# A change to a kernel

A Trainium2 kernel in raw Bass. Each change is traced through the code before it is run; then its result is given, and at the end why.

## The inputs

From the reference program:

~~~python
D_MODEL = 2048
BATCH = 1
SEQ = 256
DEPTH = 1
CHUNK = 64
PLE_DIM = 256
EPS = 1e-6
ATT_HEAD_DIM = 64
ATT_WIDTH = D_MODEL // 2
ATT_HEADS = ATT_WIDTH // ATT_HEAD_DIM
BAND_CHUNKS = 9
MAX_REL_DIST = 256
GLA_HEADS = 4
GLA_WIDTH = D_MODEL // 2
GLA_DV = GLA_WIDTH // GLA_HEADS
GLA_KEY_WIDTH = GLA_WIDTH // 2
GLA_DK = GLA_KEY_WIDTH // GLA_HEADS
GLA_GATE_RANK = 16
GLA_GATE_TAU = 16.0
MIX_WIDTH = ATT_WIDTH + GLA_WIDTH
IN_SPLITS = (ATT_WIDTH, ATT_WIDTH, ATT_WIDTH,
             GLA_KEY_WIDTH, GLA_KEY_WIDTH,
             GLA_WIDTH, GLA_WIDTH,
             GLA_GATE_RANK)
IN_PROJ_WIDTH = sum(IN_SPLITS)
D_FF = 5632
CONV_WIDTH = 3
HEAD_DIM = 64
A_Q_HEADS = 16
A_KV_HEADS = 4
A_GROUP = A_Q_HEADS // A_KV_HEADS
WINDOW = 128
B_HEADS = 16
BLOCK = 128
D_FF_2 = ((8 * D_MODEL // 3 + 255) // 256) * 256
A_Q_W = A_Q_HEADS * HEAD_DIM
A_KV_W = A_KV_HEADS * HEAD_DIM
B_W = B_HEADS * HEAD_DIM
IN_WIDTH = sum(IN_SPLITS_2)
_drawn_inputs = setup_inputs
def setup_inputs(seed=0):
    out = dict(first_inputs(seed))
    for name, value in second_inputs(seed + 1).items():
        if name != "x":
            out[name + "_2"] = value
    return out
def setup_inputs(seed=0):
    import zlib
    import numpy as np
    out = dict(_drawn_inputs(seed))
    spreads = {}
    factors = {'b_ffn_conv': 3.537,
     'norm_ple_w': 6.219,
     'norm_mix_g_2': 5.25,
     'sink_logits_2': 34.841,
     'norm_ffn_g_2': 4.071,
     'norm_final_g_2': 7.633}
    for name, (base, spread) in spreads.items():
        noise = np.random.default_rng([zlib.crc32(name.encode()), seed]).standard_normal(out[name].shape)
        drawn = base * np.exp(spread * noise) if base else spread * noise
        out[name] = __import__('jax').numpy.asarray(drawn.astype(out[name].dtype))
    for name, factor in factors.items():
        out[name] = (out[name] * factor).astype(out[name].dtype)
    return out
~~~

## The kernel

This version passes the check below. Parts that the changes do not touch are left out, as marked.

~~~python
from collections import namedtuple
from contextlib import ExitStack
import concourse.bass as bass
from concourse import mybir
F32 = mybir.dt.float32
F32R = mybir.dt.float32r
ACT = mybir.ActivationFunctionType
ALU = mybir.AluOpType
AXX = mybir.AxisListType.X
P = 128
T = 256
TB = T // P
D = 2048
KT = D // P
# ... lines 15 to 19 left out
HEADS = 16
PAIRS = HEADS // 2
# ... lines 22 to 25 left out
GLA_DV = 256
# ... lines 27 to 38 left out
FKT = FF // P
# ... lines 40 to 46 left out
C_OUT1 = C_IN1 + GATE1 // NT * 8
C_UP1 = C_OUT1 + D // NT * 8
C_DOWN1 = C_UP1 + 2 * FF // NT * 8
C_PROJ = C_DOWN1
C_PLE = C_PROJ + D // NT
C_IN2 = C_PLE + D // NT * 8
C_BR = C_IN2 + 8704 // NT * 8
C_OUT2 = C_BR + D // NT * 8
C_UP2 = C_OUT2 + D // NT * 8
# ... lines 56 to 68 left out
G_Y1 = G_X1 + 8
G_F1 = G_Y1 + 4
G_P = G_F1 + 8
G_PLE = G_P + 1
G_X2 = G_PLE + 8
G_M2 = G_X2 + 8
G_F2 = G_M2 + 8
X_PLE, X_NORM = 0, 4
N_IN1, N_F1, N_PLE, N_END1, N_IN2, N_F2, N_END2 = range(7)
# ... lines 78 to 95 left out
def landed(n):
    return sum(2 if m < C_OUT1 and (m - C_IN1) // 8 in QK_TILES else 1 for m in range(n % RING, n + 1, RING))
# ... lines 98 to 103 left out
Quad = namedtuple("Quad", "n half step j seven entry loads reused slots emptied rounded summed split opens ends")
def quads(stages, slots, between):
    made, loads = [], [0] * ENTRIES
    multiplied, rounded, summed, split = DOWN1[:4]
    for first_half, orders, at_end in stages:
        if made:
            multiplied, rounded, summed, split = [n + more for n, more in zip((multiplied, rounded, summed, split), between)]
        filled, at, behind = [0] * slots, FIRST_SLOT, [0] * ENTRIES
        for half, order in enumerate(orders):
            sevens = [i for i, (_, seven) in enumerate(order) if seven]
            for i, (j, seven) in enumerate(order):
# ... lines 115 to 131 left out
                made.append(Quad(len(made), first_half + half, i, j, seven, e, loads[e], behind[e], places, emptied,
                                 rounded, summed, split, i == group[0], i == group[-1]))
                behind[e] = split + 1
# ... lines 135 to 141 left out
    sevens, eights = iter(sevens), iter(eights)
# ... lines 143 to 180 left out
OUT_SEVENS, PLE_SEVENS = 2, 2
OUT_MERGES, PLE_MERGES = 8, 8
OUT1 = Counts(0, 0, 0, 0, 0, 0)
DOWN1 = behind_counts(OUT1, OUT_SEVENS, OUT_MERGES)
ACT_STEPS = 10
SLOTS, FIRST_SLOT, ENTRIES = 15, 4, 3
# ... lines 187 to 191 left out
UP_BETWEEN = [sum(n) for n in zip(out_counts(PLE_SEVENS), out_counts(OUT_SEVENS), UP_COUNTS)]
QUADS = quads(((0, ORDERS[0], True), (2, ORDERS[1], False)), SLOTS, UP_BETWEEN)
QUADS1, QUADS2 = QUADS[:2 * PER_HALF], QUADS[2 * PER_HALF:]
LAST = QUADS1[-1]
PLE = Counts(multiplied_by(LAST.n), LAST.rounded + 1, LAST.summed, LAST.split + 1, DOWN1.copied + 2, DOWN1.merged + 16)
OUT2 = behind_counts(PLE, PLE_SEVENS, PLE_MERGES)
UP_USED, UP_ROUNDED, UP_SUMMED, UP_SPLIT, UP_COPIED, UP_MERGED = behind_counts(OUT2, OUT_SEVENS, OUT_MERGES)
# ... lines 199 to 208 left out
def two_blocks_kernel(nc, x, p, norm_mix_w, w_in, rel_bias, w_gate_up, b_gate, gla_norm_w, w_out, norm_ffn_w,
# ... lines 210 to 212 left out
    with ctx:
# ... lines 214 to 236 left out
        A = sb("A", [P, KT, 2, T], F32R)
        AH, AL = A[:, :, 0, :], A[:, :, 1, :]
# ... lines 239 to 249 left out
        base = place[0] + (-place[0]) % 512
# ... lines 251 to 285 left out
        gnw = sb("gnw", [P, GLA_DV // P], at=o2 + 32000)
        QT1 = sb("QT1", [P, PAIRS, T], at=o1)
        KT1 = sb("KT1", [P, PAIRS, T], at=o2)
# ... lines 289 to 295 left out
        ZH = sb("ZH", [P, KT, T], F32R, at=o1)
        ZL = sb("ZL", [P, KT, T], F32R, at=o2)
# ... lines 298 to 310 left out
        SR = sb("SR", [P, 2, 7 * P], at=tail)
# ... lines 312 to 328 left out
        ASH = sb("ASH", [P, 2, 4 * P], F32R, at=base + (FKT + 32) * T * 4)
        ASL = sb("ASL", [P, 2, 4 * P], F32R, at=base + 32 * T * 4)
        ASF = sb("ASF", [P, 2, 4 * P], at=base + 32 * T * 4)
# ... lines 332 to 343 left out
        buffers1 = out_buffers("out1", OUT_SEVENS, base + 8192, (base + 28672, o2 + 16384), base + 16384, o2 + 24576, base)
        buffers_ple = out_buffers("ple", PLE_SEVENS, base + 28672, (free2, free2 + 8192), free2 + 16384, free2 + 22528,
                                  free2 + 28672)
        ple_gate = sb("ple_gate", [P, TB, NT], at=o3 + 4096)
        buffers2 = out_buffers("out2", OUT_SEVENS, free2, (base + (FKT + 36) * T * 4, free2 + TB * 2 * D * 4), tail,
# ... lines 349 to 362 left out
        QT2 = sb("QT2", [P, PAIRS, T], at=stationary + 16384)
# ... lines 364 to 375 left out
        QK3 = sb("QK3", [P, PAIRS, 2, T], at=stationary + 16384)
# ... lines 377 to 388 left out
        MH = sb("MH", [P, KT, T], F32R, at=base)
        ML = sb("ML", [P, KT, T], F32R, at=base + 16384)
# ... lines 391 to 398 left out
        turned, turned_hi, turned_lo = sem("turned"), sem("turned_hi"), sem("turned_lo")
# ... lines 400 to 430 left out
        o_full, o_hi, o_lo = sem("o_full"), sem("o_hi"), sem("o_lo")
# ... lines 432 to 450 left out
        q_hi, q_sum, q_lo, q_used = sem("q_hi"), sem("q_sum"), sem("q_lo"), sem("q_used")
# ... lines 452 to 457 left out
        def gain(w, kt):
            return gnw[:, kt % 2:kt % 2 + 1] if w is gnw else nw[:, w, kt:kt + 1]
# ... lines 460 to 499 left out
        def _(sp):
# ... lines 501 to 552 left out
            out_weights(w_out, C_OUT1, OUT1, OUT_SEVENS)
# ... lines 554 to 578 left out
            for q in QUADS1:
# ... lines 580 to 585 left out
                if q.half == 1 and q.step == 12:
# ... lines 587 to 595 left out
            out_weights(w_ple_gate, C_PLE, PLE, PLE_SEVENS)
# ... lines 597 to 600 left out
            out_weights(w_out2, C_OUT2, OUT2, OUT_SEVENS)
# ... lines 602 to 712 left out
        def _(pe):
            def chunk(H, L, kt, base, j, a, first, last, it=None, per=0, into=acc):
# ... lines 715 to 717 left out
                for k in range(CHUNK_KT):
                    if n < 2:
                        pe.wait_ge(*((first_lo, n + 1), (lo_done, n + 1))[k])
                    if n == 0:
                        pe.wait_ge(*((first_xlo, 1), (turned_lo, 1))[k])
                    for tb in range(TB):
# ... lines 724 to 726 left out
                        pe.matmul(o, H[:, kt + k, cols], WH[:, s, k], start=begin, stop=False)
                        pe.matmul(o, H[:, kt + k, cols], WL[:, s, k], start=False, stop=False)
                        mm = pe.matmul(o, L[:, kt + k, cols], WH[:, s, k], start=False, stop=end)
                mm.then_inc(chunk_used, 1)
            def tile(H, L, nk, base, j0, a, count, it=None, per=0, each=1, kt0=0, between=None, groups=None, into=acc):
                if into is acc:
                    pe.wait_ge(acc_free[a], count if it is None else count + each * it)
                for q in range(nk // CHUNK_KT):
                    if groups is not None and base + j0 + q:
                        pe.wait_ge(turned_lo, groups + kt0 // 2 + q + 1)
                    chunk(H, L, kt0 + CHUNK_KT * q, base, j0 + q, a, q == 0, q == nk // CHUNK_KT - 1, it, per, into)
                    if between is not None:
                        between(q)
            def turn(src, group, gs, ready=None, every=False):
                for g in gs:
# ... lines 742 to 746 left out
                    if n >= 4:
                        pe.wait_ge(turned_lo, n - 3)
# ... lines 749 to 760 left out
            def turned_tile(src, group, H, L, nk, base, a, count, ready=None, ahead=False, also=None):
# ... lines 762 to 770 left out
                tile(H, L, nk, base, 0, a, count, groups=group, between=rest)
            def out_seven(H, L, n, j, k, sevens, closes, o, buffers, free):
                cols, first, last = [slice(tb * P, (tb + 1) * P) for tb in range(TB)], k == 0, k == sevens - 1
                wh, wl, sh, sl = four(WH, n), four(WL, n), buffers.high, buffers.low[k % 2]
# ... lines 775 to 778 left out
                def raw(into, kt, tb, h, l, begin, end):
                    return product(into, H[:, kt, cols[tb]], L[:, kt, cols[tb]], h, l, begin, end)
                def summed(into, m, h, l, begin, end):
                    at = slice(m * P, (m + 1) * P)
                    return product(into, buffers.ah[:, j, at], buffers.al[:, j, at], h, l, begin, end)
# ... lines 784 to 797 left out
            def out_tiles(src, group, H, L, base, count, ready, o, sevens, buffers, banks_read, after):
                order, places = out_order(sevens), out_places(sevens)
                last = [max(i for i, (r, j) in enumerate(order) if r == role and j >= sevens) for role in range(2)]
                turned_tile(src, group, H, L, KT, base, 0, pair(count, 0), ready, True)
                pe.wait_ge(acc_free[1], pair(count, 1))
                for i, (role, j) in enumerate(order):
                    if i in places:
                        out_seven(H, L, base + 8 + i, j, places.index(i), sevens, i == places[-1] and i > last[0], o, buffers,
                                  pair(count, 0) + 1)
                    elif i - 1 not in places:
                        chunk(H, L, 2 * j, base + 8, i, 1 - role, i == 0,
                              (i == last[role] and (role or i > places[-1]), i == last[role]))
                def behind(q):
                    if q == 0:
                        pe.wait_ge(merged, o.merged + banks_read)
                    after(q)
                tile(H, L, KT, base, 24, 1, pair(count, 1) + 1, between=behind)
# ... lines 815 to 870 left out
            tile(AH, AL, KT, C_IN1, 0, 0, A_IN1, groups=G_X1, between=turn_next)
# ... lines 872 to 968 left out
            def band_slot(s):
# ... lines 970 to 973 left out
                if p is not None:
                    if p >= 2:
                        pe.wait_ge(o_lo, p - 1)
# ... lines 977 to 998 left out
            for n in range(1, GATE1 // NT):
                tile(AH, AL, KT, C_IN1 + 8 * n, 0, n % 2, A_IN1 + n // 2,
                     between=lambda q: in1_slot(8 * n + q))
            pe.wait_ge(o_lo, PAIRS)
            out_tiles(y1_cols, G_Y1 - 4, ZH, ZL, C_OUT1, A_OUT1, lambda n: (yg_done, n - 1), OUT1, OUT_SEVENS,
                      buffers1, 8, turn_ahead(x_cols, G_F1, slices_of(A_OUT1), 2, 6))
# ... lines 1005 to 1034 left out
            def last_groups(q):
                if q == 1:
                    turn(x_cols, G_F1, [6, 7], slices_of(A_OUT1))
                if q < 3:
                    pe.wait_ge(turned_lo, G_F1 + 2 * q + 4)
# ... lines 1040 to 1045 left out
            pe.wait_ge(turned_lo, G_F1 + 2)
# ... lines 1047 to 1092 left out
            def free_banks(q):
                if q.half % 2 and q.step == 0:
# ... lines 1095 to 1122 left out
            def projected(n):
# ... lines 1124 to 1128 left out
                pe.wait_ge(turned_lo, G_P + 1)
# ... lines 1130 to 1137 left out
            for n in range(D // NT):
                turn(x_cols, G_PLE, [n], whole_slices(0))
                projected(n)
            out_tiles(x_cols, G_PLE, AH, AL, C_PLE, A_PLE, whole_slices(0), PLE, PLE_SEVENS, buffers_ple, 5,
# ... lines 1142 to 1145 left out
            def turn_window(q):
                if q >= 4:
                    pe.wait_ge((qk_copied, qk_copied_v)[q % 2], PAIRS // 2 + (q - 4) // 2 + 1)
                if q < 4:
                    turn_four(PAIRS + q, lambda b, tb: PQ[:, tb, QA2 + (2 * q + b) * P:QA2 + (2 * q + b + 1) * P], q)
                else:
                    pe.wait_ge(kd_done, 7)
                    turn_four(PAIRS + q,
# ... lines 1154 to 1156 left out
            def window_slot(s):
# ... lines 1158 to 1160 left out
                if p is not None:
                    turn_weights(p, PAIRS + p, PB2, 1)
                p = pair_at(WINDOW_SLOTS, s)
                if p is not None:
                    if p == 0:
                        pe.wait_ge(qk_copied, PAIRS // 2 + 3)
                        pe.wait_ge(qk_copied_v, PAIRS // 2 + 3)
                    if p >= 2:
                        pe.wait_ge(o_lo, PAIRS + p - 1)
                    scores(p, PAIRS + p, QT2, KT2, lambda h: h // GROUP)
# ... lines 1171 to 1175 left out
                if q >= 0:
                    if q in (0, 2):
                        pe.wait_ge(o_lo, 2 * PAIRS - 1 + q // 2)
                    if q >= 4:
                        pe.wait_ge((qk_copied, qk_copied_v)[q % 2], PAIRS // 2 + 3 + (q - 4) // 2 + 1)
                    turn_four(PAIRS + 6 + q,
# ... lines 1182 to 1202 left out
            def stick_slot(s):
# ... lines 1204 to 1207 left out
                if p is not None:
                    pe.wait_ge((qk_copied, qk_copied_v)[p % 2], PAIRS // 2 + 3 + p // 2 + 1)
                    if p >= 2:
                        pe.wait_ge(o_lo, 2 * PAIRS + p - 1)
                    elif p == 0:
                        pe.wait_ge(qk_copied, PAIRS // 2 + 7)
                        pe.wait_ge(qk_copied_v, PAIRS // 2 + 7)
# ... lines 1215 to 1226 left out
            pe.wait_ge(o_lo, 3 * PAIRS)
            tile(AH, AL, KT // 2, C_BR, 0, 0, A_BR[0], into=tp)
            tile(AH, AL, KT // 2, C_BR, 4, 1, A_BR[1], kt0=KT // 2)
            with pe.Fori(1, D // NT - 1) as i:
                tile(AH, AL, KT // 2, C_BR, 0, 0, A_BR[0], i, 8)
                tile(AH, AL, KT // 2, C_BR, 4, 1, A_BR[1], i, 8, kt0=KT // 2)
# ... lines 1233 to 1237 left out
            tile(AH, AL, KT // 2, C_BR + 8 * n, 0, 0, A_BR[0] + n)
            tile(AH, AL, KT // 2, C_BR + 8 * n, 4, 1, A_BR[1] + n, kt0=KT // 2,
                 between=turn_ahead(m_cols, G_M2, slices_merged, 0))
            out_tiles(m_cols, G_M2, MH, ML, C_OUT2, A_OUT2, slices_merged, OUT2, OUT_SEVENS, buffers2, 8,
                      turn_ahead(x_cols, G_F2, slices_of(A_OUT2), 2))
# ... lines 1243 to 1256 left out
            turned_tile(x_cols, G_F2, AH, AL, KT, C_UP2, 0, A_UP2[0], slices_of(A_OUT2), ahead=True)
            tile(AH, AL, KT, C_UP2, 8, 1, A_UP2[1])
            def gate_up_seven(it, i, j, k, opens, ends, closes):
# ... lines 1260 to 1265 left out
                def raw(o, kt, tb, h, l, begin, end):
                    return product(o, AH[:, kt, cols[tb]], AL[:, kt, cols[tb]], h, l, begin, end)
# ... lines 1268 to 1285 left out
            def with_sevens(it):
# ... lines 1287 to 1289 left out
                for i, (a, j) in enumerate(order):
# ... lines 1291 to 1294 left out
                    elif i - 1 not in places:
                        chunk(AH, AL, 2 * j, C_UP2 + 16 * it, i, a, i == 0,
                              (i == last[a] and (a or i > places[-1]), i == last[a]))
                    turn_last(i)
            for it in range(1, FF // NT):
                if UP_SEVENS[it]:
                    with_sevens(it)
                else:
                    tile(AH, AL, KT, C_UP2 + 16 * it, 0, 0, A_UP2[0] + it, between=turn_h(it - 1, it == 1))
                    tile(AH, AL, KT, C_UP2 + 16 * it, 8, 1, A_UP2[1] + it)
# ... lines 1305 to 1307 left out
            for q in QUADS2[:-2]:
                free_banks(q)
                if q.half == 2 and q.step == 2:
# ... lines 1311 to 1314 left out
                else:
                    eight(q, turn_h(FF // NT - 1, False) if q.half == 2 and q.step == 0 else None)
# ... lines 1317 to 1326 left out
        def _(act):
# ... lines 1328 to 1338 left out
            def turn(H, group, gs, w=None):
                for g in gs:
                    n = group + g
                    act.wait_ge(turned, n + 1)
                    if w is None:
                        last = act.activation(H[:, 2 * g:2 * g + 2, :].rearrange("p a t -> p (a t)"), tp[:, n % 4, :],
                                              ACT.Copy)
                    else:
                        for k in range(2):
                            last = act.activation(H[:, 2 * g + k, :], tp[:, n % 4, k * T:(k + 1) * T], ACT.Copy,
                                                  scale=gain(w, 2 * g + k))
                    last.then_inc(turned_hi, 1)
            def squares(ready, norm, slices=range(4), junk=junk):
                for n in slices:
                    act.wait_ge(*ready(n))
                    if norm == 0 and n == 0:
                        act.wait_ge(sums_clear, 1)
                    if norm and n == 0:
                        act.wait_ge(sums, norm)
                    for tb in range(TB):
                        k = 8 * norm + 2 * n + tb
# ... lines 1360 to 1363 left out
            def sqrt_of(norm):
                act.wait_ge(mean, norm + 1)
                act.activation(sroot[:], smean[:], ACT.Sqrt).then_inc(root, 1)
            def hi_and_turn(base, j0, H, group, gs, w=None):
                for g in gs:
                    hi(base, [j0 + g - gs[0]])
                    turn(H, group, [g], w)
            def start(base, H, group, w, ready, norm, done=0):
                for n in range(4):
                    hi_and_turn(base, 4 + n, H, group, [4 + n], w)
                    if n >= done:
                        squares(ready, norm, [n])
                if done:
                    hi(base, [8])
                sqrt_of(norm)
# ... lines 1379 to 1383 left out
            def out_sums(base, k, o, buffers, between=None):
# ... lines 1385 to 1389 left out
                for m in range(2):
                    act.wait_ge(q_sum, o.summed + OUT_SUMS + 3 * k + 1 + 2 * m)
                    act.activation(buffers.high[:, 2 * m:2 * m + 2], buffers.sums[k % 2][:, 2 * m:2 * m + 2],
                                   ACT.Copy).then_inc(q_hi, 1)
            def out_chunks(base, o, sevens, buffers, behind_first=None, behind_pair=None):
                hi(base, [8])
                act.wait_ge(q_sum, o.summed + OUT_SUMS)
                act.activation(buffers.ah[:], buffers.af[:], ACT.Copy).then_inc(q_hi, 1)
                hi(base, [9])
                out_sums(base, 0, o, buffers, behind_first)
                hi(base, range(12, 14))
                out_sums(base, 1, o, buffers)
# ... lines 1402 to 1406 left out
                else:
                    out_sums(base, 2, o, buffers)
                    hi(base, range(20, 24))
                act.wait_ge(q_used, o.used + sevens)
                act.activation(buffers.p1[:, 0, :], tp[:, 0, :], ACT.Copy).then_inc(p1_copied, 1)
# ... lines 1412 to 1459 left out
            def out_hi(H, kt, p, g):
                act.wait_ge(o_full, g + 1)
                act.activation(H[:, kt, :], tp[:, banks(p)[0], 0:T], ACT.Copy).then_inc(o_hi, 1)
# ... lines 1463 to 1541 left out
            def band_slot(s):
# ... lines 1543 to 1549 left out
                if p is not None:
                    out_hi(ZH, p, p, p)
# ... lines 1552 to 1565 left out
            hi_and_turn(C_OUT1, 4, ZH, G_Y1 - 4, range(4, 8), gnw)
            out_chunks(C_OUT1, OUT1, OUT_SEVENS, buffers1, behind_pair=lambda: squares(slices_of(A_OUT1), N_F1, [0]))
            hi(C_OUT1, range(24, 28))
            squares(slices_of(A_OUT1), N_F1, [1])
            hi(C_OUT1, range(28, 30))
            hi_and_turn(C_OUT1, 30, AH, G_F1, range(5), 1)
            squares(slices_of(A_OUT1), N_F1, [2])
            hi_and_turn(C_OUT1, 35, AH, G_F1, [5], 1)
            hi(C_UP1, [4])
            turn(AH, G_F1, [6, 7], 1)
# ... lines 1576 to 1658 left out
            for q in QUADS1[3:]:
                roundings(q)
                if q.step == PER_HALF - 2:
                    copy_p1(q.half)
                if q.half == 1 and q.step in (13, 15):
                    n = (q.step - 13) // 2
# ... lines 1665 to 1669 left out
            turn(AH, G_PLE, [0], 2)
            act.wait_ge(q_used, multiplied_by(QUADS1[-1].n))
            hi(C_PROJ, [3])
            turn(AH, G_PLE, [1], 2)
            for n in range(D // NT):
# ... lines 1675 to 1678 left out
                if n < 2:
                    turn(AH, G_PLE, [2 + n], 2)
                hi(C_PROJ, [4 + n])
            start(C_PLE, AH, G_PLE, 2, whole_slices(0), N_PLE)
            def gate(a, it, first=False):
                act.wait_ge(inv_ready, N_PLE + 1)
                act.wait_ge(chunk_used, C_PLE + 8 * (a + 1) + 16 * it)
                if not first:
                    act.wait_ge(x_scaled, X_PLE + 2 * it + a)
                for tb in range(TB):
                    last = act.activation(GT[:, tb, :], acc[:, a, tb, :], ACT.Sigmoid, scale=inv[:, N_PLE, tb:tb + 1])
                last.then_inc(acc_free[a], 1)
            def gate_of_pair(role):
                act.wait_ge(merged, PLE.merged + (5, 7)[role])
                if role:
                    act.wait_ge(acc_free[0], A_PLE + 2)
                whole = (ple_gate, buffers_ple.p1)[role]
                for tb in range(TB):
                    last = act.activation(whole[:, tb, :], whole[:, tb, :], ACT.Sigmoid, scale=inv[:, N_PLE, tb:tb + 1])
                last.then_inc(merged, 1)
            out_chunks(C_PLE, PLE, PLE_SEVENS, buffers_ple, behind_first=lambda: gate(0, 0, first=True))
            gate_of_pair(0)
            hi(C_PLE, range(24, 28))
            gate_of_pair(1)
            for n in range(3):
                hi(C_PLE, [28 + n])
                if n < 2:
                    squares(slices_scaled(X_PLE), N_END1, [n])
            hi_and_turn(C_PLE, 31, XH, G_X2, range(4), 3)
            gate(1, 1)
            hi(C_PLE, [35])
# ... lines 1710 to 1717 left out
            def copy_window(q):
                m = PAIRS + q
# ... lines 1720 to 1727 left out
            for s in range(8 * (S_TILE - W_TILE)):
# ... lines 1729 to 1732 left out
                if p is not None:
                    copy_weights(p, PAIRS + p, PT2)
                p = pair_at(WINDOW_SLOTS, s - WEIGH)
                if p is not None:
                    out_hi(AH, p, p, PAIRS + p)
# ... lines 1738 to 1742 left out
                if q >= 0:
                    copy_pair(QT3, KT3, PAIRS + 6 + q, q, q % 4)
            act.wait_ge(inv_both, 1)
            def gates(n):
                a = (S_TILE + n) % 2
                act.wait_ge(chunk_used, C_IN2 + 8 * (S_TILE + n + 1))
                if n == 4:
                    act.wait_ge(o_full, 2 * PAIRS)
# ... lines 1751 to 1756 left out
            act.wait_ge(qk_turned, 2 * PAIRS + 6)
# ... lines 1758 to 1762 left out
            for s in range(8 * (IN2_TILES - S_TILE)):
                hi(C_IN2, [8 * S_TILE + 4 + s])
                p = pair_at(STICK_SLOTS, s - TRIANGLE)
                if p is not None:
                    for h in (2 * p, 2 * p + 1):
                        act.wait_ge(arg_full, h + 1)
                        act.wait_ge(o_full, 2 * PAIRS + p)
                        act.activation(SA[:, h % 2, :], tp[:, banks(p)[h % 2], 0:3 * P], ACT.Exp).then_inc(a_done, 1)
                p = pair_at(STICK_SLOTS, s - STICK_WEIGH)
                if p is not None:
                    out_hi(AH, PAIRS + p, p, 2 * PAIRS + p)
# ... lines 1774 to 1792 left out
            hi_and_turn(C_BR, 32, MH, G_M2, range(4))
            hi_and_turn(C_OUT2, 4, MH, G_M2, range(4, 8))
            out_chunks(C_OUT2, OUT2, OUT_SEVENS, buffers2)
            hi(C_OUT2, range(24, 30))
            hi_and_turn(C_OUT2, 30, AH, G_F2, range(4), 4)
            hi(C_OUT2, range(34, 36))
            start(C_UP2, AH, G_F2, 4, slices_of(A_OUT2), N_F2)
# ... lines 1800 to 1827 left out
            def up2(it, split, sums=0):
                base, places = C_UP2 + 16 * it, sevens_of(it)
                copy_at, silu_at = ((None, 11), (9, 13), (13, 15), (17, 18))[UP_SEVENS[it]]
                for i in range(8, 20):
# ... lines 1832 to 1840 left out
                    if it == 0 and i in (13, 17):
                        high, whole = ((ASH, ASF), (ASH2, ASF2))[i // 17]
                        act.wait_ge(q_sum, UP_SUMMED + (5, 10)[i // 17])
                        act.activation(high[:], whole[:], ACT.Copy).then_inc(q_hi, 1)
# ... lines 1845 to 1870 left out
            for q in QUADS2[2:]:
                roundings(q)
                if q.step == PER_HALF - 2:
                    copy_p1(q.half)
                if q.half == 3 and q.step in (3, 5):
                    squares(whole_slices(8), N_END2, [q.step // 2 - 1], junk2)
# ... lines 1877 to 1894 left out
        def _(dve):
            def lo(base, js, it=None, per=0):
                for j in js:
                    n = base + j
                    if n >= C_DOWN2:
                        continue
                    at = n if it is None else n + per * it
                    dve.wait_ge(hi_done, at + 1)
                    dve.tensor_tensor(WL[:, n % RING], WR[:, n % RING], WH[:, n % RING].bitcast(F32),
                                      ALU.subtract).then_inc(lo_done, 1)
            def turn(H, L, group, gs, w=None):
                for g in gs:
                    n = group + g
                    dve.wait_ge(turned_hi, n + 1)
                    if w is None:
                        last = dve.tensor_tensor(L[:, 2 * g:2 * g + 2, :].rearrange("p a t -> p (a t)"), tp[:, n % 4, :],
                                                 H[:, 2 * g:2 * g + 2, :].bitcast(F32).rearrange("p a t -> p (a t)"),
                                                 ALU.subtract)
                    else:
                        for k in range(2):
                            last = dve.scalar_tensor_tensor(
                                L[:, 2 * g + k, :], tp[:, n % 4, k * T:(k + 1) * T], gain(w, 2 * g + k),
                                H[:, 2 * g + k, :].bitcast(F32), ALU.mult, ALU.subtract)
                    last.then_inc(turned_lo, 1)
            def norm(n):
                dve.wait_ge(squared, 8 * (n + 1))
                dve.tensor_reduce(ssum[:], ss[:], AXX, ALU.add).then_inc(sums, 1)
                dve.wait_ge(sums, n + 1)
                dve.tensor_scalar(smean[:], ssum[:], 1.0 / D, EPS, ALU.mult, ALU.add).then_inc(mean, 1)
                dve.wait_ge(root, n + 1)
                dve.reciprocal(inv[:, n, :], sroot[:]).then_inc(inv_ready, 1)
                dve.wait_ge(inv_ready, n + 1)
# ... lines 1927 to 1932 left out
                dve.wait_ge(chunk_used, end + per * it)
                for tb in range(TB):
                    xs = X[:, tb, bass.ds(n * NT, NT)]
                    last = dve.tensor_tensor(xs, acc[:, a, tb, :], xs, ALU.add)
                last.then_inc(acc_free[a], 1)
            def lo_and_turn(base, j0, H, L, group, gs, w=None):
                for g in gs:
                    lo(base, [j0 + g - gs[0]])
                    turn(H, L, group, [g], w)
            def lo_pair(n):
# ... lines 1943 to 1962 stand in the diff
                if k > 1:
                    dve.wait_ge(q_used, o.used + k - 1)
                for m in (n, n + 1):
                    dve.wait_ge(w_loaded[m % RING], 16 * landed(m))
                dve.tensor_tensor(t[:, 0:2], r[:, 1:3], wide(r[:, 0:1], [P, 2, NT]), ALU.add).then_inc(q_sum, 1)
                dve.wait_ge(q_sum, at + 1)
# ... lines 1969 to 1976 stand in the diff
                                      buffers.high[:, 2 * m:2 * m + 2].bitcast(F32), ALU.subtract).then_inc(q_lo, 1)
            def out_merge(o, buffers, between):
                p1, q5, p7, p6 = [tp[:, k, :] for k in range(4)]
                x = [[X[:, tb, n * NT:(n + 1) * NT] for n in (1, 2)] for tb in range(TB)]
                g = buffers.p1[:, 0, :]
                dve.wait_ge(p1_copied, o.copied + 1)
                dve.tensor_tensor(g, p6, g, ALU.add).then_inc(merged, 1)
                dve.tensor_tensor(x[0][1], p1, x[0][1], ALU.add).then_inc(merged, 1)
                dve.tensor_tensor(x[0][0], q5, x[0][0], ALU.add).then_inc(merged, 1)
                dve.wait_ge(merged, o.merged + 3)
                dve.tensor_tensor(x[0][0], x[0][0], g, ALU.subtract).then_inc(merged, 1)
                between()
                dve.wait_ge(merged, o.merged + 4)
                dve.tensor_tensor(g, p7, g, ALU.add).then_inc(merged, 1)
                dve.tensor_tensor(x[1][0], q5, x[1][0], ALU.add).then_inc(merged, 1)
# ... lines 1992 to 2017 stand in the diff
                out_merge(o, buffers, lambda: lo(base, [23 if sevens == 3 else 20]))
                dve.wait_ge(merged, o.merged + 8)
                residual(1, 1, base + (20 if sevens == 3 else 18))
                lo(base, range(24 if sevens == 3 else 21, 28))
                residual(2, 0, base + 24)
                last()
                residual(3, 1, base + 32)
            dve.memset(neg_ones[:], -1.0).then_inc(ones_set, 1)
            dve.memset(smean[:], 0.0).then_inc(acc_free[0], 1)
            dve.memset(ss[:], 0.0).then_inc(sums_clear, 1)
# ... lines 2028 to 2033 left out
            dve.scalar_tensor_tensor(AL[:, 0, :], tp[:, 0, 0:T], gain(0, 0), AH[:, 0, :].bitcast(F32), ALU.mult,
                                     ALU.subtract).then_inc(first_xlo, 1)
            dve.wait_ge(turned_hi, 1)
            dve.scalar_tensor_tensor(AL[:, 1, :], tp[:, 2, 0:T], gain(0, 1), AH[:, 1, :].bitcast(F32), ALU.mult,
                                     ALU.subtract).then_inc(turned_lo, 1)
            dve.wait_ge(hi_done, 1)
            dve.tensor_tensor(WL[:, 0, 1], WR[:, 0, 1], WH[:, 0, 1].bitcast(F32), ALU.subtract).then_inc(lo_done, 1)
            turn(AH, AL, G_X1, [1], 0)
# ... lines 2042 to 2045 left out
            for n in range(2, 8):
                lo(C_IN1, [n])
                turn(AH, AL, G_X1, [n], 0)
            lo(C_IN1, [8])
            dve.wait_ge(vec_turned, 2)
            dve.tensor_copy(gnw[:], acc_bank(3)[:, 6 * KT:6 * KT + GLA_DV // P]).then_inc(gnw_in, 1)
# ... lines 2052 to 2056 left out
            norm(N_IN1)
# ... lines 2058 to 2073 left out
            def out_lo(H, L, kt, p, g):
                dve.wait_ge(o_hi, g + 1)
                dve.tensor_tensor(L[:, kt, :], tp[:, banks(p)[0], 0:T], H[:, kt, :].bitcast(F32),
                                  ALU.subtract).then_inc(o_lo, 1)
# ... lines 2078 to 2181 left out
            def band_slot(s):
# ... lines 2183 to 2197 left out
                if p is not None:
                    out_lo(ZH, ZL, p, p, p)
            for s in range(8, GATE1 // NT * 8):
                if s <= ROOT_SLOT + 1:
                    lo(C_IN1, [s + 4])
                    gla_slot(s)
                else:
                    band_slot(s)
                n = s // 8
                if s == 8:
                    scaled(to_p1(0), 0, C_IN1, 0, N_IN1)
                if s % 8 == 7 and n < R_TILES[0]:
                    scaled(to_p1(n), n % 2, C_IN1, n // 2, N_IN1)
                if s == SILU_SLOT + 1:
# ... lines 2212 to 2226 stand in the diff
            norm(N_F1)
            for tb in range(TB):
                last = dve.tensor_scalar(DG[:, tb, :], ident[:], inv[:, N_F1, tb:tb + 1], None, ALU.mult)
            last.then_inc(inv_spread, 1)
            dve.memset(ssum[:], 0.0).then_inc(h_lo, 1)
            lo(C_UP1, range(6, 8))
            def evac_u(a, half, it):
                dve.wait_ge(u_low, 4 * it + 2 * half + a + 1)
                dve.tensor_tensor(U[:, a], acc[:, a, :, 0:T], U[:, a], ALU.add).then_inc(acc_free[a], 1)
            def taps(a, half, it):
# ... lines 2237 to 2298 left out
            def start_sums(j):
                (a11, a21), (a12, a22) = [[CV[:, 0, k, tb * P:(tb + 1) * P] for tb in range(TB)] for k in range(2)]
# ... lines 2301 to 2304 left out
                dve.tensor_tensor(s1, a21, a22, ALU.subtract).then_inc(sums_made, 1)
                dve.tensor_tensor(s3, a11, a21, ALU.subtract).then_inc(sums_made, 1)
                dve.wait_ge(sums_made, 4 * j + 1)
                dve.tensor_tensor(s2, s1, a11, ALU.subtract).then_inc(sums_made, 1)
                dve.wait_ge(sums_made, 4 * j + 3)
                dve.tensor_tensor(s4, a12, s2, ALU.add).then_inc(sums_made, 1)
# ... lines 2311 to 2351 left out
            def behind(q):
                if q.half % 2 and q.step == 1:
                    dve.wait_ge(q_used, multiplied_by(q.n - 2))
                    add_plain(q.half - 1, 0)
                    add_plain(q.half - 1, 1)
                if q.step == PER_HALF - 2:
                    merge_first(q.half)
                elif q.step == PER_HALF - 1:
                    merge_second(q.half)
            for q in QUADS1[3:]:
                remainders(q)
                if q.half == 1 and q.step == PER_HALF - 3:
# ... lines 2364 to 2367 left out
                behind(q)
            turn(PTH, PTL, G_P, [0])
            dve.wait_ge(q_used, multiplied_by(QUADS1[-1].n) - 2)
            add_plain(1, 0)
            dve.wait_ge(q_used, multiplied_by(QUADS1[-1].n))
            add_plain(1, 1)
            turn(AH, AL, G_PLE, [0], 2)
            lo(C_PROJ, [2])
            turn(AH, AL, G_PLE, [1], 2)
            lo(C_PROJ, [3])
            for n in range(D // NT):
# ... lines 2379 to 2386 stand in the diff
                else:
                    dve.wait_ge(merged, PLE.merged + (6, 8)[n - 1])
                cols = slice(n * NT, (n + 1) * NT)
                dve.tensor_tensor(whole[:], whole[:], PP[:, :, cols], ALU.mult).then_inc(g_mul, 1)
                dve.wait_ge(g_mul, n + 1)
                dve.tensor_tensor(X[:, :, cols], X[:, :, cols], whole[:], ALU.add).then_inc(x_scaled, 1)
            def merge_gate(between):
                n, (p1, g) = PLE.merged, [buffers_ple.p1[:, tb, :] for tb in range(TB)]
                q5, p7, p6 = [tp[:, k, :] for k in range(1, 4)]
                s0, s1 = [ple_gate[:, tb, :] for tb in range(TB)]
                dve.wait_ge(p1_copied, PLE.copied + 1)
                dve.tensor_tensor(g, p6, p1, ALU.add).then_inc(merged, 1)
                between()
                dve.wait_ge(chunk_used, C_PLE + (20 if PLE_SEVENS == 3 else 18))
                dve.wait_ge(merged, n + 1)
                dve.tensor_tensor(s0, acc[:, 1, 0, :], g, ALU.subtract).then_inc(merged, 1)
                dve.wait_ge(merged, n + 2)
                dve.tensor_tensor(g, p7, g, ALU.add).then_inc(merged, 1)
                dve.wait_ge(merged, n + 3)
                dve.tensor_tensor(s1, acc[:, 1, 1, :], g, ALU.subtract).then_inc(acc_free[1], 1)
                dve.tensor_tensor(s0, q5, s0, ALU.add).then_inc(merged, 1)
                dve.wait_ge(acc_free[1], A_PLE + 1)
                dve.tensor_tensor(s1, q5, s1, ALU.add).then_inc(merged, 1)
            def add_gate():
                dve.wait_ge(merged, PLE.merged + 6)
                dve.wait_ge(chunk_used, C_PLE + 24)
                for tb in range(TB):
# ... lines 2414 to 2422 stand in the diff
            lo(C_PLE, range(21, 23))
            gated(1, ple_gate)
            lo(C_PLE, range(23, 28))
            add_gate()
            gated(2, buffers_ple.p1)
            lo(C_PLE, range(28, 31))
            lo_and_turn(C_PLE, 31, XH, XL, G_X2, range(4), 3)
            gated(D // NT - 1)
            lo(C_PLE, [35])
            lo_and_turn(C_IN2, 4, XH, XL, G_X2, range(4, 8), 3)
            lo(C_IN2, [8])
            norm(N_END1)
# ... lines 2435 to 2443 left out
            norm(N_IN2)
# ... lines 2445 to 2473 left out
            def copy_window(q):
                m = PAIRS + q
# ... lines 2476 to 2485 left out
            for s in range(8 * (S_TILE - W_TILE)):
# ... lines 2487 to 2498 left out
                if p is not None:
                    out_lo(AH, AL, p, p, PAIRS + p)
                q = s - STICK_TURN
                if q >= 0:
                    copy_pair(QT3, KT3, PAIRS + 6 + q, q, q % 4)
# ... lines 2504 to 2513 left out
            for s in range(8 * (IN2_TILES - S_TILE)):
# ... lines 2515 to 2529 left out
                if p is not None:
                    out_lo(AH, AL, PAIRS + p, p, 2 * PAIRS + p)
# ... lines 2532 to 2537 left out
                dve.tensor_tensor(ga, acc[:, 0] if first is None else first, ga, ALU.mult).then_inc(acc_free[0], 1)
                second()
                dve.wait_ge(chunk_used, 8 * n + (C_BR + 8))
                dve.tensor_tensor(gb, acc[:, 1], gb, ALU.mult).then_inc(acc_free[1], 1)
                dve.wait_ge(acc_free[0], n + (A_BR[0] + 1))
                dve.wait_ge(acc_free[1], n + (A_BR[1] + 1))
                dve.tensor_tensor(ga, ga, gb, ALU.add).then_inc(m_ready, 1)
            merge(0, lambda: lo(C_BR, range(8, 12)), tp[:, 0:TB, :])
            with dve.Fori(1, D // NT - 1) as i:
                lo(C_BR, range(4, 8), i, 8)
# ... lines 2548 to 2556 stand in the diff
                dve.wait_ge(chunk_used, C_UP2 + 16 + 16 * it)
                if UP_SEVENS[it]:
                    dve.wait_ge(merged, UP_MERGED + merges_ahead(it) + 6)
                    for tb in range(TB):
                        dve.tensor_tensor(HB[:, tb, :], acc[:, 1, tb, :], HB[:, tb, :], ALU.add).then_inc(merged, 1)
                else:
                    dve.wait_ge(acc_free[0], A_UP2[0] + it + 1)
                for tb in range(TB):
                    if UP_SEVENS[it]:
                        dve.wait_ge(merged, UP_MERGED + merges_ahead(it) + 7 + tb)
                    up = HB[:, tb, :] if UP_SEVENS[it] else acc[:, 1, tb, :]
# ... lines 2568 to 2587 left out
            def sums_of_activations(whole, first, n):
                kts = slice(2 * first, 2 * first + 2 * whole.shape[1])
                dve.wait_ge(turned_lo, G_F2 + first + whole.shape[1])
                dve.tensor_tensor(whole[:].rearrange("p j (k t) -> p (j k) t", t=T), AH[:, kts, :].bitcast(F32),
                                  AL[:, kts, :].bitcast(F32), ALU.add).then_inc(q_sum, 1)
                a11, a21, a12, a22 = [whole[:, :, k * P:(k + 1) * P] for k in range(4)]
                dve.wait_ge(q_sum, UP_SUMMED + n + 1)
                dve.tensor_tensor(a22, a21, a22, ALU.subtract).then_inc(q_sum, 1)
                dve.wait_ge(q_sum, UP_SUMMED + n + 2)
                dve.tensor_tensor(a21, a11, a21, ALU.subtract).then_inc(q_sum, 1)
                dve.wait_ge(q_sum, UP_SUMMED + n + 3)
                dve.tensor_tensor(a11, a22, a11, ALU.subtract).then_inc(q_sum, 1)
                dve.wait_ge(q_sum, UP_SUMMED + n + 4)
                dve.tensor_tensor(a12, a12, a11, ALU.add).then_inc(q_sum, 1)
            def sums_of_blocks(n, k):
                r = four(WR, n)
                for m in (n, n + 1):
                    dve.wait_ge(w_loaded[m % RING], 16 * landed(m))
                if k:
                    dve.wait_ge(q_used, UP_USED + k)
                at = ACT_STEPS + 3 * k
                dve.tensor_tensor(USF[:, 0:2], r[:, 1:3], wide(r[:, 0:1], [P, 2, NT]), ALU.add).then_inc(q_sum, 1)
                dve.wait_ge(q_sum, UP_SUMMED + at + 1)
                dve.tensor_tensor(USF[:, 2], USF[:, 0], r[:, 2], ALU.add).then_inc(q_sum, 1)
                dve.wait_ge(q_sum, UP_SUMMED + at + 2)
                dve.tensor_tensor(USF[:, 3], USF[:, 2], r[:, 3], ALU.add).then_inc(q_sum, 1)
# ... lines 2614 to 2625 left out
            def make_sums(it, n):
                a11, a21, a12, a22 = [SR[:, 0:n, k * P:(k + 1) * P] for k in range(3, 7)]
                n = 4 * (SUM_J + it)
                dve.tensor_tensor(a22, a21, a22, ALU.subtract).then_inc(sums_made, 1)
                dve.wait_ge(sums_made, n + 1)
                dve.tensor_tensor(a21, a11, a21, ALU.subtract).then_inc(sums_made, 1)
                dve.wait_ge(sums_made, n + 2)
                dve.tensor_tensor(a11, a22, a11, ALU.subtract).then_inc(sums_made, 1)
                dve.wait_ge(sums_made, n + 3)
                dve.tensor_tensor(a12, a12, a11, ALU.add).then_inc(sums_made, 1)
            def up2(it, split, sums=0):
                base = C_UP2 + 16 * it
                places, sums_at = sevens_of(it), (None, 12, 13, 16)[UP_SEVENS[it]]
# ... lines 2639 to 2646 stand in the diff
                            gated_h(it)
                        split([i])
                    if i == sums_at:
                        gate_sums(it)
                    if it == 0 and i in (11, 15):
                        sums_of_activations((ASF, ASF2)[i // 15], (0, 2)[i // 15], (0, 5)[i // 15])
                    if it == 0 and i in (14, 18):
                        high, low, whole = ((ASH, ASL, ASF), (ASH2, ASL2, ASF2))[i // 18]
                        dve.wait_ge(q_hi, UP_ROUNDED + (1, 2)[i // 18])
                        dve.tensor_tensor(low[:], whole[:], high[:].bitcast(F32), ALU.subtract).then_inc(q_lo, 1)
                if UP_SEVENS[it] < 3:
                    gated_h(it)
                if UP_SEVENS[it + 1]:
                    k = sevens_ahead(it + 1)
                    sums_of_blocks(base + 20, k)
                    lo_pair(base + 20)
# ... lines 2663 to 2691 left out
            for q in QUADS2[2:]:
                remainders(q)
                behind(q)
                if q.half == 3 and q.step in (11, 13):
                    weight((q.step - 11) // 2)
# ... lines 2697 to 2748 left out
~~~

## The check

Each version is built for the chip and then run in the instruction-level simulator with its race detector on. The run must end, and the outputs must be finite and agree with the reference within bounds. A version can fail by a data race, a semaphore race, a deadlock, NaN or inf, wrong values, a read of memory that it has not written, or a refusal by the build. The simulator fills memory that was never written with NaN and refuses most reads of bytes that still belong to an earlier tile.

## Change 1, to the kernel above

~~~diff
--- before.py
+++ after.py
@@ -1943,20 +1943,23 @@
                 dve.wait_ge(hi_done, n + 2)
                 dve.tensor_tensor(four(WL, n)[:, 1:], four(WR, n)[:, 1:], four(WH, n)[:, 1:].bitcast(F32),
                                   ALU.subtract).then_inc(lo_done, 2)
-            def out_activations(H, L, o, buffers):
+            def out_activations(step, H, L, o, buffers):
                 whole, n = buffers.af, o.summed
                 kts = slice(0, 2 * whole.shape[1])
-                dve.tensor_tensor(whole[:].rearrange("p j (k t) -> p (j k) t", t=T), H[:, kts, :].bitcast(F32),
-                                  L[:, kts, :].bitcast(F32), ALU.add).then_inc(q_sum, 1)
                 a11, a21, a12, a22 = [whole[:, :, k * P:(k + 1) * P] for k in range(4)]
-                dve.wait_ge(q_sum, n + 1)
-                dve.tensor_tensor(a22, a21, a22, ALU.subtract).then_inc(q_sum, 1)
-                dve.wait_ge(q_sum, n + 2)
-                dve.tensor_tensor(a21, a11, a21, ALU.subtract).then_inc(q_sum, 1)
-                dve.wait_ge(q_sum, n + 3)
-                dve.tensor_tensor(a11, a22, a11, ALU.subtract).then_inc(q_sum, 1)
-                dve.wait_ge(q_sum, n + 4)
-                dve.tensor_tensor(a12, a12, a11, ALU.add).then_inc(q_sum, 1)
+                if step == 0:
+                    dve.tensor_tensor(whole[:].rearrange("p j (k t) -> p (j k) t", t=T), H[:, kts, :].bitcast(F32),
+                                      L[:, kts, :].bitcast(F32), ALU.add).then_inc(q_sum, 1)
+                elif step == 1:
+                    dve.wait_ge(q_sum, n + 1)
+                    dve.tensor_tensor(a22, a21, a22, ALU.subtract).then_inc(q_sum, 1)
+                    dve.wait_ge(q_sum, n + 2)
+                    dve.tensor_tensor(a21, a11, a21, ALU.subtract).then_inc(q_sum, 1)
+                elif step == 2:
+                    dve.wait_ge(q_sum, n + 3)
+                    dve.tensor_tensor(a11, a22, a11, ALU.subtract).then_inc(q_sum, 1)
+                    dve.wait_ge(q_sum, n + 4)
+                    dve.tensor_tensor(a12, a12, a11, ALU.add).then_inc(q_sum, 1)
             def out_blocks(base, k, o, buffers):
                 n, t, at = base + 8 + (2, 6, 10)[k], buffers.sums[k % 2], o.summed + OUT_SUMS + 3 * k
                 r = four(WR, n)
@@ -1969,8 +1972,7 @@
                 dve.tensor_tensor(t[:, 2], t[:, 0], r[:, 2], ALU.add).then_inc(q_sum, 1)
                 dve.wait_ge(q_sum, at + 2)
                 dve.tensor_tensor(t[:, 3], t[:, 2], r[:, 3], ALU.add).then_inc(q_sum, 1)
-            def out_low(base, k, o, buffers):
-                lo_pair(base + 8 + (2, 6, 10)[k])
+            def out_low(k, o, buffers):
                 for m in range(2):
                     dve.wait_ge(q_hi, o.rounded + 2 * k + m + 2)
                     dve.tensor_tensor(buffers.low[k % 2][:, 2 * m:2 * m + 2], buffers.sums[k % 2][:, 2 * m:2 * m + 2],
@@ -1992,26 +1994,33 @@
                 dve.wait_ge(merged, o.merged + 6)
                 dve.tensor_tensor(x[1][1], g, x[1][1], ALU.add).then_inc(merged, 1)
                 dve.tensor_tensor(x[1][0], x[1][0], g, ALU.subtract).then_inc(merged, 1)
-            def out_first(base, H, L, o, buffers):
-                out_activations(H, L, o, buffers)
-                lo(base, range(8, 10))
+            def out_first(base, H, L, o, buffers, turn_rest, behind=None):
+                for g in range(4, 8):
+                    out_activations(g - 4, H, L, o, buffers)
+                    turn_rest(g)
+                if behind is not None:
+                    behind()
+                out_blocks(base, 0, o, buffers)
+                lo(base, [8])
                 dve.wait_ge(q_hi, o.rounded + 1)
                 dve.tensor_tensor(buffers.al[:], buffers.af[:], buffers.ah[:].bitcast(F32), ALU.subtract).then_inc(q_lo, 1)
-                out_blocks(base, 0, o, buffers)
+                lo(base, [9])
             def out_rest(base, sevens, o, buffers):
-                lo(base, range(12, 14))
                 out_blocks(base, 1, o, buffers)
-                out_low(base, 1, o, buffers)
+                lo_pair(base + 14)
+                out_low(1, o, buffers)
                 lo(base, range(16, 18))
                 if sevens == 3:
                     out_blocks(base, 2, o, buffers)
-                    out_low(base, 2, o, buffers)
+                    lo_pair(base + 18)
+                    out_low(2, o, buffers)
                 else:
                     lo(base, range(18, 20))
-            def out_residuals(base, H, L, sevens, o, buffers, last):
-                out_first(base, H, L, o, buffers)
+            def out_residuals(base, sevens, o, buffers, last):
+                lo_pair(base + 10)
                 residual(0, 0, base + 8)
-                out_low(base, 0, o, buffers)
+                out_low(0, o, buffers)
+                lo(base, range(12, 14))
                 out_rest(base, sevens, o, buffers)
                 if sevens == 3:
                     lo(base, range(20, 23))
@@ -2212,15 +2221,16 @@
                     yg(R_TILES[0])
             yg(R_TILES[1])
             dve.wait_ge(gnw_in, 1)
-            lo_and_turn(C_OUT1, 4, ZH, ZL, G_Y1 - 4, range(4, 8), gnw)
+            dve.wait_ge(o_lo, PAIRS)
+            out_first(C_OUT1, ZH, ZL, OUT1, buffers1,
+                      lambda g: lo_and_turn(C_OUT1, g, ZH, ZL, G_Y1 - 4, [g], gnw))
             def last_lo(base, group, w, ahead=4):
                 def go():
                     lo(base, range(28, 30))
                     lo_and_turn(base, 30, AH, AL, group, range(ahead), w)
                     lo(base, range(30 + ahead, 36))
                 return go
-            dve.wait_ge(o_lo, PAIRS)
-            out_residuals(C_OUT1, ZH, ZL, OUT_SEVENS, OUT1, buffers1, last_lo(C_OUT1, G_F1, 1, 6))
+            out_residuals(C_OUT1, OUT_SEVENS, OUT1, buffers1, last_lo(C_OUT1, G_F1, 1, 6))
             lo(C_UP1, [4])
             turn(AH, AL, G_F1, [6, 7], 1)
             lo(C_UP1, [5])
@@ -2379,8 +2389,9 @@
                 if n < 2:
                     turn(AH, AL, G_PLE, [2 + n], 2)
                 lo(C_PROJ, [4 + n])
-            lo_and_turn(C_PLE, 4, AH, AL, G_PLE, range(4, 8), 2)
-            norm(N_PLE)
+            dve.wait_ge(turned_lo, G_PLE + PLE_SEVENS)
+            out_first(C_PLE, AH, AL, PLE, buffers_ple, lambda g: lo_and_turn(C_PLE, g, AH, AL, G_PLE, [g], 2),
+                      lambda: norm(N_PLE))
             def gated(n, whole=GT):
                 if n in (0, 3):
                     dve.wait_ge(acc_free[n % 2], A_PLE + n // 2 + 1)
@@ -2414,9 +2425,9 @@
                     whole = buffers_ple.p1[:, tb, :]
                     last = dve.tensor_tensor(whole, acc[:, 0, tb, :], whole, ALU.add)
                     last.then_inc(*((acc_free[0], 1) if tb else (merged, 1)))
-            dve.wait_ge(turned_lo, G_PLE + PLE_SEVENS)
-            out_first(C_PLE, AH, AL, PLE, buffers_ple)
-            out_low(C_PLE, 0, PLE, buffers_ple)
+            lo_pair(C_PLE + 10)
+            out_low(0, PLE, buffers_ple)
+            lo(C_PLE, range(12, 14))
             gated(0)
             out_rest(C_PLE, PLE_SEVENS, PLE, buffers_ple)
             merge_gate(lambda: lo(C_PLE, [20]))
@@ -2548,9 +2559,9 @@
                 merge(i, lambda: lo(C_BR, range(8, 12), i, 8))
             lo(C_BR, range(28, 32))
             merge(D // NT - 1, lambda: lo_and_turn(C_BR, 32, MH, ML, G_M2, range(4)))
-            lo_and_turn(C_OUT2, 4, MH, ML, G_M2, range(4, 8))
             dve.wait_ge(turned_lo, G_M2 + OUT_SEVENS)
-            out_residuals(C_OUT2, MH, ML, OUT_SEVENS, OUT2, buffers2, last_lo(C_OUT2, G_F2, 4))
+            out_first(C_OUT2, MH, ML, OUT2, buffers2, lambda g: lo_and_turn(C_OUT2, g, MH, ML, G_M2, [g]))
+            out_residuals(C_OUT2, OUT_SEVENS, OUT2, buffers2, last_lo(C_OUT2, G_F2, 4))
             lo_and_turn(C_UP2, 4, AH, AL, G_F2, range(4, 8), 4)
             norm(N_F2)
             def gated_h(it):
@@ -2639,8 +2650,8 @@
                 for i in range(8, 20):
                     if i in places:
                         k = sevens_ahead(it) + places.index(i)
+                        sums_of_blocks(base + i, k)
                         lo_pair(base + i)
-                        sums_of_blocks(base + i, k)
                         lo_sums(k)
                     elif i - 1 not in places:
                         if i == 18 and UP_SEVENS[it] == 3:
~~~

### Trace

1. Hunks in order.
 - `out_activations` gains `step`: add at 0, two subtracts at 1, the last two operations at 2 (`buffers.af`, `q_sum`).
 - `out_low` loses its `lo_pair`.
 - `out_first` takes `turn_rest` and `behind`, runs the steps between turns of groups 4 to 7, and puts `out_blocks(base, 0)` before `lo(base, [8])` (`w_loaded`, `q_sum`, `q_hi`, `q_lo`, `lo_done`).
 - `out_rest` and `out_residuals` place `lo_pair` and `lo(12, 13)` explicitly.
 - Call sites OUT1, PLE and OUT2 move `out_first` ahead of the last four turns. PLE passes `norm(N_PLE)` as `behind`.
 - `up2`: `sums_of_blocks` now precedes `lo_pair` (WR, USF, `q_used`).

2. Steps of `out_activations`. `range(4, 8)` gives `g - 4` = 0, 1, 2, 3. Step 0 raises `q_sum` to n+1. Step 1 waits n+1 and n+2 and ends at n+3. Step 2 waits n+3 and n+4 and ends at n+5. Step 3 matches no branch. The sequence is still add, a22, a21, a11, a12, five increments, each dependent read behind its wait. The views `a11` to `a12` are rebuilt from `whole` on every call. Arithmetic and counts are unchanged.

3. Do the inputs exist at step 0? `af` is viewed as two groups of four 128-column blocks, like `ASF`, for two sevens, so `kts` is 0 to 4: groups 0 and 1.
 - OUT1: ZH and ZL tiles 0 to 7 are written by `out_hi`/`out_lo` for pairs 0 to 7, and `dve.wait_ge(o_lo, PAIRS)` now precedes `out_first`.
 - PLE: `turn(... [0], 2)`, `[1]` and `[2 + n]` run earlier, and the wait for `turned_lo` at `G_PLE + PLE_SEVENS` is moved along.
 - OUT2: the last `merge` turns `range(4)` of G_M2, and the wait for `G_M2 + OUT_SEVENS` stands in front.
 Groups 4 to 7 touch tiles 8 to 15, disjoint from `kts`.

4. Turn indices. `lo_and_turn(C_OUT1, g, ..., [g], gnw)` computes `j0 + g - gs[0]` = g, so chunks 4, 5, 6, 7 go with groups 4, 5, 6, 7, as `range(4, 8)` from j0 = 4 gave. The PLE call keeps gain 2 and the OUT2 call keeps `w=None`.

5. Does `lo_done` still count chunks in order? New sequence per phase: 4 to 7 in the turns, 8, 9, then pair 10 and 11, 12 and 13, pair 14 and 15, 16 and 17, 18 and 19 (sevens is 2). Each index appears once, ascending. A PE wait for `lo_done` n+1 still means chunk n's low half.

6. Can `out_blocks(base, 0)` ahead of lo 8 and 9 deadlock? It waits for `w_loaded` of base+10 and base+11. Their ring slots were last held by chunks base+10-RING and base+11-RING. PE can finish base+7 without lo 8, since lo 4 to 7 and `turned_lo` through group 7 are already issued; a ring of four or more therefore suffices. The ACT code rounds four chunks ahead (`hi_and_turn(base, 4 + n` with n from 0), so the ring holds at least that. The SP weight loop is left out. The `q_used` wait is only for k > 1.

7. ACT against DVE. ACT: hi 8, wait `q_sum` at summed+OUT_SUMS, round `ah`, raise `q_hi`, hi 9, `out_sums(0)`. DVE: activations, blocks, lo 8, wait `q_hi`, `al`, lo 9, pair 10. Every ACT wait is on something DVE issued without needing a later ACT step. For PLE, `start` does its squares and `sqrt_of` before `out_chunks`, while DVE's `behind()` runs `norm` before blocks. `gate(0, 0)` waits for `inv_ready`, raised by that norm, and for `chunk_used` at C_PLE+8, which needs only lo through 7. No cycle.

8. Can ACT's wait for n+5 be met by the n+6 of `out_blocks`? The a12 add is issued before the block add on DVE, with turns 6 and 7 between, and the Trainium skill's PSUM page calls the VectorE queue strict FIFO; the skill pages warn that this does not make a same-engine read-after-write safe. Here turn 7 stands behind a wait for `turned_hi`, and no block operation reads `af`. The new block add would need to complete before a12, several VectorE operations earlier. This closes on the strict FIFO.

9. `lo_pair(base + 10)` ahead of `residual(0, 0, base + 8)`. It needs `hi_done` base+12. ACT's hi 10 and 11 come with `out_sums(0)`, whose opening lines are left out. PE's chunk base+8 writes accumulator 1 (`1 - role`), so it does not need the residual of accumulator 0. `lo(12, 13)` now precedes `gated(0)`; hi 12 and 13 follow `out_sums(0)`, whose `q_sum` and `q_hi` steps need no gated result, and ACT frees accumulator 0 by `gate(0, 0, first=True)`. Closed.

10. WR reuse. In each out phase the blocks still read WR before the pair's `lo_done`. In `up2`, reading before `lo_pair` makes `lo_done` a later mark than the sums' read, so an SP release on it becomes safer. The new delay on `lo_pair(base + i)` is `q_used` at `UP_USED + k`, the previous seven, whose low halves and sums DVE issued earlier. Seven k alone needs this pair. The unchanged look-ahead code already runs `sums_of_blocks(base + 20, k)` before `lo_pair`.

11. Does `af` land on bytes still in use, now that it is written before turns 4 to 7? For OUT1 the fourth address is `o2 + 24576`; two sevens make 4096 bytes, ending at `o2 + 28672` if that argument is `af`. ZL ends at `o2 + 16384`, and `gnw`, still read by the turns, starts at `o2 + 32000`. Both are clear. Which argument is `af`, and where y1, m and `junk` lie, is in left-out lines.

12. What ordering did the old place give? In OUT1 and OUT2 it stood behind PE's transposes of groups 4 to 7. In PLE it stood behind those, `projected(3)` and the squares of `norm(N_PLE)`. Now only `af` moves before these, `projected(3)` excepted; blocks still follow all turns and, in PLE, the norm. A clash needs y1, m or `junk` inside a 4096-byte `af`. No printed address shows one, and `buffers_ple` uses `free2`, while `junk` is also written by squares during `out_chunks` of OUT1. The suspicion stays open but unsupported.

13. Operands are the same tiles and engines as before, only moved; no allocation changes. `out_residuals` has both printed callers updated, as do `out_first`, `out_low` and `out_activations`.

14. Forecast: counts, chunk order and cross-engine waits close. The riskiest new access is step 0's early write of `buffers.af`, closed for its inputs by `dve.wait_ge(o_lo, PAIRS)` and the two moved `turned_lo` waits; the remaining risk is a memory overlap in lines left out, which would show as a data race. A pass is the likelier result.

Verdict before the run: it passes the check (chance of passing: 75 in 100).

### Result

The version passed the check. It also gave the right result on a Trainium2 chip.

## Why change 1 passed

A near version deadlocked:

~~~text
DeadlockException: Deadlock detected!
simulate(): machine quiescent with 51 timeline(s) still parked — deadlock:
  core 0 I-14941: parked on SemWait { wait: SyncWait { sync_type: semaphore, id: 123, ant_name: Some("mean"), wait_mode: sem_ge_imm, wait_value: Some(3), wait_reg: None }, receive_overhead_ns: 8 }
  core 0 I-19077: parked on SemWait { wait: SyncWait { sync_type: semaphore, id: 104, ant_name: Some("hi_done"), wait_mode: sem_ge_imm, wait_value: Some(317), wait_reg: None }, receive_overhead_ns: 7 }
[cut]
~~~

From that version to this one:

~~~diff
--- before.py
+++ after.py
@@ -1995,8 +1995,10 @@
                 dve.tensor_tensor(x[1][1], g, x[1][1], ALU.add).then_inc(merged, 1)
                 dve.tensor_tensor(x[1][0], x[1][0], g, ALU.subtract).then_inc(merged, 1)
-            def out_first(base, H, L, o, buffers, turn_rest):
+            def out_first(base, H, L, o, buffers, turn_rest, behind=None):
                 for g in range(4, 8):
                     out_activations(g - 4, H, L, o, buffers)
                     turn_rest(g)
+                if behind is not None:
+                    behind()
                 out_blocks(base, 0, o, buffers)
                 lo(base, [8])
@@ -2389,6 +2391,6 @@
                 lo(C_PROJ, [4 + n])
             dve.wait_ge(turned_lo, G_PLE + PLE_SEVENS)
-            out_first(C_PLE, AH, AL, PLE, buffers_ple, lambda g: lo_and_turn(C_PLE, g, AH, AL, G_PLE, [g], 2))
-            norm(N_PLE)
+            out_first(C_PLE, AH, AL, PLE, buffers_ple, lambda g: lo_and_turn(C_PLE, g, AH, AL, G_PLE, [g], 2),
+                      lambda: norm(N_PLE))
             def gated(n, whole=GT):
                 if n in (0, 3):
~~~

The place most easily broken is the PLE phase, where `norm(N_PLE)` sits relative to the new `out_first`. ACT enters that phase through `start(C_PLE, ...)`, which ends in `sqrt_of(norm)`: `act.wait_ge(mean, norm + 1)`. N_PLE is 2, so ACT waits for `mean` at 3. Only after that does `out_chunks` begin, with `hi(base, [8])` and the rounding of `buffers.ah`. On DVE, `mean` reaches 3 only inside `norm(N_PLE)`.

In the near version `norm(N_PLE)` followed the whole of `out_first`, which contains `lo(base, [8])`. That call waits for `hi_done` at base+9, an increment ACT gives only after `sqrt_of`. Each engine waited for the other. The message shows both ends: one instruction parked on `mean` at 3, one on `hi_done` at 317. That 317 is C_PLE+9 is likely; the constant's value is not printed.

In this version `behind()` runs `norm(N_PLE)` after the four turns and before `lo(base, [8])`, so `mean` rises first. The norm's own `squared` wait is met by the squares in `start`, all ahead of `sqrt_of`. OUT1 and OUT2 pass no `behind`; the ACT lines printed there put no `sqrt_of` between their turns and `out_chunks`. The rule, that in-order queues must not wait crosswise, comes from the code and the message.

The trace in hindsight. The forecast was right. Step 7 decided it: it set ACT's `sqrt_of` before `out_chunks` and DVE's norm before the blocks, which is the order the near version broke. It did not single this out as the riskiest place; step 14 chose the early write of `buffers.af` instead. Step 12's order for PLE agrees with the printed lines: PE runs `projected(n)` for every n before it enters `out_tiles` for PLE, whose `turned_tile` handles the turned groups (part of its body is left out), and the old place followed DVE's turns of groups 4 to 7 and `norm(N_PLE)`. Steps 11 and 12 rested on left-out addresses, step 9 on the hidden opening of `out_sums`; step 6 on a hidden SP loop. The pass settles those doubts for the simulator, and the chip result was right.

To carry over. When a step that waits for another engine's later work is moved earlier on an in-order queue, list what that other engine must pass first, and check that this queue issues it ahead of the new wait.
